# Transformer block with attention, product-key experts, gated mixer and feed-forward layer

A Trainium2 kernel in Tile, and a series of changes to it. Each change is traced through the code, then its result is given.

The kernel runs attention, an expert layer in `peer`, a mixer and a feed-forward layer in turn, and each phase opens its own SBUF and PSUM pools. Projections split fp32 operands into a high and a low part, and `mm3` accumulates three products in PSUM. In `queries`, sixteen query chunks each give 16 best subkeys per token, and the generator `level2`, advanced one step per chunk, combines a group of four chunks into the expert indices `self.ef` and the softmax weights `self.g` of two heads. `gates` spreads these weights into a DRAM table, while `more` computes Gelu activations ahead into 34 rotating `gel` slots, the first 20 activation tiles passing through DRAM. Dependences tracked on every tile order the engines, and the order of the Python code decides which write a read sees.

## The inputs

The reference program's inputs, by name, type and shape:

~~~text
x: float32 [1, 512, 1024]
norm1_g: float32 [1, 1024]
w_in: float32 [1, 1024, 3080]
b_forget: float32 [1, 8]
w_out: float32 [1, 1024, 1024]
norm2_g: float32 [1, 1024]
peer_wq: float32 [1, 1024, 2048]
peer_subkeys: float32 [1, 8, 2, 128, 128]
peer_u: float32 [1, 16384, 1024]
peer_v: float32 [1, 16384, 1024]
normf_g: float32 [1024]
c_2: float32 [1, 1024]
positions_2: int32 [1, 512]
ada_w_2: float32 [1, 1024, 6144]
ada_b_2: float32 [1, 6144]
norm_mix_g_2: float32 [1, 1024]
w_in_2: float32 [1, 1024, 9216]
conv_w_2: float32 [1, 3, 1024]
ret_w_out_2: float32 [1, 1024, 1024]
conv_w_out_2: float32 [1, 1024, 1024]
mix_w_out_2: float32 [1, 1024, 1024]
norm_ffn_g_2: float32 [1, 1024]
ffn_w_gate_2: float32 [1, 1024, 2816]
ffn_w_up_2: float32 [1, 1024, 2816]
ffn_w_down_2: float32 [1, 2816, 1024]
final_norm_g_2: float32 [1024]
~~~

## The kernel

This version passes the check below. Parts that the changes do not touch are left out, as marked.

~~~python
from contextlib import ExitStack, contextmanager
import numpy as np
import concourse.bass as bass
import concourse.tile as tile
from concourse import mybir
from concourse._compat import with_exitstack
F32 = mybir.dt.float32
F32R = mybir.dt.float32r
BF16 = mybir.dt.bfloat16
I32 = mybir.dt.int32
U32 = mybir.dt.uint32
AF = mybir.ActivationFunctionType
OP = mybir.AluOpType
AX = mybir.AxisListType
T = 512
D = 1024
KD = 8
NTB = 4
NH = 8
HD = 64
HB = 22
NEXP = 16384
EPS = 1e-6
NEG = -1e30
LOW = -3.0e38
FP16 = mybir.dt.float16
ND = 3
GT = ND * 128
GSCALE = 2.0 ** 14
LEAD = 34
FAR = 20
NA = 5
LQ = (3,)
LU = (3,)
MT = 3
PACE = 1.0
ME = 8
MG = 1
GB = 8
VT = 3
NROW = 3
CAND = [(a, 16 // (a + 1)) for a in range(16)]
NCAND = sum(n for _, n in CAND)
def f32(ap):
    return ap.bitcast(F32)
def some(ap, s):
    return ap.rearrange("p (b t) -> p b t", t=128)[:, s]
ALL = slice(0, 4)
HALF = (slice(0, 2), slice(2, 4))
TAIL = (slice(0, 4, 3), slice(1, 3))
class Stats:
    def __init__(self, b):
        self.b = b
        self.ps = b.bank("at", "st")
        self.sum = b.tmp.tile([128, T], F32, tag="sum", bufs=1, name="sum")
        self.first = True
    def add(self, k, x, s=ALL):
        b, nc = self.b, self.b.nc
        sq = self.sum if k == 0 else b.tmp.tile([128, T], F32, tag="sq", bufs=2, name="sq")
        nc.scalar.activation(some(sq, s), some(x, s), AF.Square)
        if 0 < k < KD - 1:
            nc.vector.tensor_tensor(some(self.sum, s), some(self.sum, s), some(sq, s), OP.add)
        if k >= KD - 2:
            src = sq if k == KD - 1 else self.sum
            for tb in range(NTB)[s]:
                nc.tensor.matmul(self.ps[:, tb:tb + 1], lhsT=src[:, tb * 128:tb * 128 + 128], rhs=b.mean_w,
                                 start=self.first, stop=k == KD - 1, skip_group_check=True)
                self.first = False
    def mean(self, s=ALL):
        return self.ps[:, s]
class Builder:
    def __init__(self, ctx, tc, a, out):
# ... lines 73 to 77 left out
        self.const = ep(tc.tile_pool(name="const", bufs=1))
        dram = ep(tc.tile_pool(name="dram", bufs=1, space=bass.MemoryType.DRAM))
        self.dr = {"negc": dram.tile([8, T], F32, name="negc_d"),
                   "gates": dram.tile([128, GT // 16, 128, 16], F32, name="gates_d"),
                   "gel": dram.tile([FAR, 128, GT], F32, name="gel_d")}
        self.big = ep(tc.tile_pool(name="big", bufs=1))
        self.w = ep(tc.tile_pool(name="w", bufs=3))
    @contextmanager
    def phase(self, name, slots, t2, banks, small=2):
        self.nt2, self.banks = t2, banks
        with ExitStack() as s:
            if slots:
                self.act = s.enter_context(self.tc.tile_pool(name="act" + name, bufs=slots, reuse_waits="tile"))
            self.tmp = s.enter_context(self.tc.tile_pool(name="tmp" + name, bufs=2, reuse_waits="tile"))
            self.small = s.enter_context(self.tc.tile_pool(name="small" + name, bufs=small, reuse_waits="tile"))
            self.psp = s.enter_context(self.tc.tile_pool(name="ps" + name, bufs=1, space=bass.MemoryType.PSUM, reuse_waits="tile"))
            yield
    def bank(self, tag, name, shape=(128, 512)):
        return self.psp.tile(list(shape), F32, tag=tag, bufs=self.banks[tag], name=name)
    def slot(self, shape, dt, name):
        return self.act.tile(shape, dt, tag="slot", name=name)
    def mm(self, name="mm"):
        return self.bank("mm", name)
    def t2(self, name, dt=F32, shape=(128, 512)):
        return self.tmp.tile(list(shape), dt, tag="t2", bufs=self.nt2, name=name)
    def wload(self, src, shape, low=None, to=None):
        nc = self.nc
        ws = self.w.tile(shape, F32, tag="ws", bufs=4, name="ws")
        nc.sync.dma_start(ws, src)
        wh, wl = to or (self.w.tile(shape, F32R, tag=n, bufs=3, name=n) for n in ("wh", "wl"))
        nc.scalar.activation(wh, ws, AF.Copy)
        (low or nc.vector).tensor_tensor(wl, ws, f32(wh), OP.subtract)
        return wh, wl
    def mm3(self, out, wh, wl, xh, xl, first, last):
        mm = self.nc.tensor.matmul
        mm(out, lhsT=wh, rhs=xh, start=first, stop=False)
        mm(out, lhsT=wh, rhs=xl, start=False, stop=False)
        mm(out, lhsT=wl, rhs=xh, start=False, stop=last)
    def proj_chunk(self, out, src, xh, xl, nk=KD, per=None, low=None):
        per = per or nk
        for k0 in range(0, nk, per):
            n = min(per, nk - k0)
            wh, wl = self.wload(src[:, k0:k0 + n, :], [128, n, 128], low)
            for k in range(n):
                self.mm3(out, wh[:, k], wl[:, k], xh[:, k0 + k], xl[:, k0 + k],
                         k0 + k == 0, k0 + k == nk - 1)
# ... lines 124 to 140 left out
    def split(self, hi, lo, src):
        self.nc.scalar.activation(hi, src, AF.Copy)
        self.nc.vector.tensor_tensor(lo, src, f32(hi), OP.subtract)
    def rsqrt(self, ms, name, eps=EPS):
        nc = self.nc
        v, w, y, t = (self.small.tile(list(ms.shape), F32, name=f"{name}{i}") for i in range(4))
        nc.vector.tensor_scalar(v, ms, float(eps), None, op0=OP.add)
        nc.vector.tensor_scalar(t.bitcast(I32), v.bitcast(I32), 1, None, op0=OP.logical_shift_right)
        nc.vector.tensor_scalar(y.bitcast(I32), t.bitcast(I32), -1.0, float(0x5F3759DF), op0=OP.mult, op1=OP.add)
        nc.vector.tensor_scalar(w, v, -0.5, None, op0=OP.mult)
        for _ in range(3):
            nc.vector.tensor_tensor(t, y, y, OP.mult)
            nc.vector.tensor_tensor(t, t, w, OP.mult)
            nc.vector.scalar_tensor_tensor(y, t, 1.5, y, op0=OP.add, op1=OP.mult)
        return y
    def spread(self, r, p=None):
        n = r.shape[1]
        if p is None:
            p = self.bank("at", "spread", (128, 4, 128))
        for i in range(n):
            self.nc.tensor.transpose(p[:, i], r[:, i:i + 1].to_broadcast([128, 128]), self.ident)
        return p[:, :n]
    def consts(self):
        nc, a, c = self.nc, self.a, self.const
        self.hT = self.big.tile([128, KD, T], F32, name="hT")
        self.xh = self.big.tile([128, KD, T], F32R, name="xh")
        self.xl = self.big.tile([128, KD, T], F32R, name="xl")
        self.xt = self.big.tile([128, D], F32, name="xt")
        self.mean_w = c.tile([128, 1], F32, name="mean_w")
        nc.vector.memset(self.mean_w, 1.0 / D)
        self.vec = c.tile([128, a["vecs"].shape[1]], F32, name="vec")
        nc.scalar.dma_start(self.vec, a["vecs"])
        self.ones1 = c.tile([128, 1], F32, name="ones1")
# ... lines 174 to 176 left out
    def consts2(self):
        nc, a, c = self.nc, self.a, self.const
        self.ident = c.tile([128, 128], F32, name="ident")
        nc.sync.dma_start(self.ident, a["k_ident"])
        tri = c.tile([128, 128], F32, name="tri")
        nc.sync.dma_start(tri, a["k_tri"])
        self.bf = c.tile([8, 1], F32, name="bf")
        nc.sync.dma_start(self.bf, a["b_forget"])
        self.identb = c.tile([128, 128], BF16, name="identb")
        nc.vector.tensor_copy(self.identb, self.ident)
        self.tri = c.tile([128, 128], BF16, name="trib")
        nc.vector.tensor_copy(self.tri, tri)
    def ada(self, j):
        nc, a = self.nc, self.a
        if j == 0:
            self.cs = self.const.tile([128, KD], F32, name="cs")
            nc.scalar.activation(self.cs, self.v["c"], AF.Silu)
            self.mod = self.const.tile([128, 48], F32, name="mod")
        acc = self.tmp.tile([128, D], F32, tag="fa", bufs=2, name="ada")
        for k in range(KD):
            w = self.w.tile([128, D], F32, tag="ws", bufs=4, name="ws")
            nc.sync.dma_start(w, a["ada_w"][j, k])
            f = self.cs[:, k:k + 1]
            if k == 0:
                nc.scalar.activation(acc, w, AF.Copy, scale=f)
            elif k < NA:
                nc.vector.scalar_tensor_tensor(acc, w, f, acc, op0=OP.mult, op1=OP.add)
            else:
                nc.scalar.activation(w, w, AF.Copy, scale=f)
                nc.gpsimd.tensor_tensor(acc, acc, w, OP.add)
        p = self.bank("pt", "adaps")
        for m in range(8):
# ... lines 209 to 212 left out
        if j == 5:
            self.gs = self.const.tile([128, 16], F32, name="gs")
# ... lines 215 to 217 left out
    def norm_split(self, s, g, r, shift=None, each=None, p=None):
        nc = self.nc
        rs = self.spread(r, p)
        for k in range(KD):
# ... lines 222 to 224 left out
            if shift is not None:
                nc.scalar.activation(xh, y, AF.Identity, bias=shift[:, k:k + 1])
                if k % 2:
                    nc.scalar.activation(y, y, AF.Identity, bias=shift[:, k:k + 1])
                else:
                    nc.vector.scalar_tensor_tensor(xl, y, shift[:, k:k + 1], f32(xh), op0=OP.add, op1=OP.subtract)
            else:
                nc.scalar.activation(xh, y, AF.Copy)
            if shift is None or k % 2:
                (nc.gpsimd if k % 2 else nc.vector).tensor_tensor(xl, y, f32(xh), OP.subtract)
            if each:
                each(k, y)
    def proj_halves(self, outs, srcs, mid):
        w = [self.wload(i, [128, KD, 128], self.nc.gpsimd) for i in srcs]
        for h in range(2):
            if h:
                mid()
            t = slice(256 * h, 256 * h + 256)
            for o, (wh, wl) in zip(outs, w):
                for k in range(KD):
                    self.mm3(o[:, t], wh[:, k], wl[:, k], self.xh[:, k, t], self.xl[:, k, t], k == 0, k == KD - 1)
    def attention(self):
# ... lines 247 to 252 left out
        r = self.const.tile([128, NTB], F32, name="r1")
# ... lines 254 to 257 left out
        for b in range(4):
# ... lines 259 to 263 left out
            if b == 3:
# ... lines 265 to 267 left out
                nc.vector.tensor_copy(r, self.rsqrt(st.mean(), "n1"))
            next(half[0])
        for _ in range(2):
            next(half[1])
        self.norm_split(ALL, g, r)
        for _ in half[1]:
# ... lines 274 to 277 left out
        p = self.mm("fg")
        self.proj_chunk(p, a["w_in_t"][16], xh, xl)
        self.forget(p)
        for c in range(8):
            ahead = self.qk(c + 1) if c < 7 else None
            self.heads(c, *qk, v, mh, ml)
            qk = ahead
            if 1 <= c <= 6:
                self.ada(c - 1)
        self.half1 = self.const.tile([128, 2], F32, name="half1")
        def after(h, st):
            r = self.rsqrt(st.mean(HALF[h]), "n2")
            if h == 0:
                self.norm_split(HALF[0], self.v["norm2_g"], r)
            else:
                nc.vector.tensor_copy(self.half1, r)
        self.resid(a["w_out"], mh, ml, ("mm", "mm"), after)
    def qk(self, c):
        nc, a, xh, xl = self.nc, self.a, self.xh, self.xl
        kind = c // 4
        ks, qh, ql = ([self.tmp.tile([128, T], F32R, tag=f"{n}{i}", name=n) for i in range(2)]
                      for n in ("ks", "qh", "ql"))
        p = self.mm("q")
        self.proj_chunk(p, a["w_in_t"][8 * kind + c % 4], xh, xl)
        for i in range(2):
            u = p[64 * i:64 * i + 64]
            nc.gpsimd.memset(f32(ql[i][64:128]), 0.0)
            nc.scalar.activation(qh[i][0:64], u, AF.Copy, scale=HD ** -0.5)
            nc.scalar.activation(qh[i][64:128], u, AF.Copy, scale=HD ** -0.5)
            nc.vector.scalar_tensor_tensor(ql[i][0:64], u, HD ** -0.5, f32(qh[i][0:64]),
                                           op0=OP.mult, op1=OP.subtract)
        p = self.mm("k")
        self.proj_chunk(p, a["w_in_t"][8 * kind + 4 + c % 4], xh, xl)
        for i in range(2):
            u = p[64 * i:64 * i + 64]
# ... lines 313 to 315 left out
    def heads(self, c, ks, qh, ql, v, mh, ml):
        nc, a = self.nc, self.a
        fox = c < 4
        den = self.small.tile([128, NTB, 2], F32, name="den")
        o = self.bank("o", "o", (128, NTB, 2, HD))
        bias = []
        for i in range(2):
            h = 2 * (c % 4) + i
            b = self.tmp.tile([128, T], F32, tag="bias", bufs=3, name="bias")
            if fox:
                nc.sync.dma_start(b, self.dr["negc"][h].partition_broadcast(128))
            else:
                nc.sync.dma_start(b, a["k_dil"][:, h])
            bias.append(b)
        for tb in range(NTB):
# ... lines 331 to 333 left out
            for i in range(2):
# ... lines 335 to 337 left out
                if fox:
                    nc.tensor.matmul(s[:, t], lhsT=self.identb, rhs=self.tri, start=False, stop=True)
                b = bias[i][:, :n] if fox else bias[i][:, 512 - n:]
                e = self.tmp.tile([128, T], F32, tag="e", bufs=4, name="e")
                m = self.small.tile([128, 1], F32, tag="m", bufs=4, name="m")
                nc.vector.tensor_tensor_reduce(e[:, :n], s[:, :n], b, scale=-1.0, scalar=3.0e38,
                                               op0=OP.add, op1=OP.min, accum_out=m)
                nc.scalar.activation(e[:, :n], e[:, :n], AF.Exp, bias=m, scale=-1.0, accum_out=den[:, tb, i:i + 1])
                pt = self.bank("pt", "pt", (128, 4, 128))
                for sb in range(tb + 1):
                    nc.tensor.transpose(pt[:, sb], e[:, sb * 128:sb * 128 + 128], self.ident)
                pts = self.tmp.tile([128, 4, 128], F32, tag="pts", bufs=3, name="pts")
                if i:
                    nc.vector.tensor_copy(pts[:, :tb + 1], pt[:, :tb + 1])
                else:
                    nc.scalar.activation(pts[:, :tb + 1], pt[:, :tb + 1], AF.Copy)
                for sb in range(tb + 1):
# ... lines 355 to 357 left out
        rd = self.small.tile([128, NTB, 2], F32, name="rd")
        nc.vector.reciprocal(rd, den)
        mix = self.tmp.tile([128, NTB, 2, HD], F32, tag="mix", bufs=1, name="mix")
        nc.vector.tensor_tensor(mix, o, rd[:, :, :, None].to_broadcast([128, NTB, 2, HD]), OP.mult)
        p = self.bank("pt", "mt")
        for tb in range(NTB):
            nc.tensor.transpose(p[:, tb * 128:tb * 128 + 128], mix[:, tb].rearrange("p i d -> p (i d)"), self.ident)
        self.split(mh[:, c], ml[:, c], p)
    def resid(self, w, xh, xl, tags, after, gate=None):
        nc = self.nc
        st = Stats(self)
        def add(m, p, t, s):
            h = self.hT[:, m, t]
            if gate is None:
                nc.vector.tensor_tensor(h, p[:, t], h, OP.add)
            else:
                nc.vector.scalar_tensor_tensor(h, p[:, t], gate[:, m:m + 1], h, op0=OP.mult, op1=OP.add)
            st.add(m, self.hT[:, m], s)
        n = KD - len(tags)
        for m in range(n):
            p = self.mm("res")
            self.proj_chunk(p, w[m], xh, xl)
            add(m, p, slice(0, T), ALL)
        keep = self.slot([128, KD - n, 2, KD, 128], F32R, "wlast")
# ... lines 382 to 391 left out
    def forget(self, p):
        nc = self.nc
        f1, f2 = (self.tmp.tile([8, 2, T], F32, tag="fa", bufs=2, name="fg") for _ in range(2))
        z, m, e, u = f1[:, 0], f1[:, 1], f2[:, 0], f2[:, 1]
        nc.vector.tensor_scalar(z, p[0:8], self.bf, None, op0=OP.add)
        nc.vector.scalar_tensor_tensor(m, z, -1.0, z, op0=OP.mult, op1=OP.min)
        nc.scalar.activation(e, m, AF.Exp)
        nc.vector.tensor_scalar(u, e, 1.0, None, op0=OP.add)
        nc.vector.tensor_scalar(m, u, 1.0, None, op0=OP.subtract)
        nc.vector.tensor_tensor(e, e, m, OP.subtract)
        nc.vector.reciprocal(m, u)
        nc.vector.tensor_tensor(e, e, m, OP.mult)
        nc.scalar.activation(m, u, AF.Ln)
        nc.vector.tensor_tensor(e, e, m, OP.add)
        nc.vector.scalar_tensor_tensor(e, z, 0.0, e, op0=OP.min, op1=OP.subtract)
        nc.vector.memset(z, 1.0)
        nc.vector.tensor_tensor_scan(u, z, e, 0.0, op0=OP.mult, op1=OP.add)
        nc.vector.tensor_scalar(z, u, -1.0, None, op0=OP.mult)
        nc.scalar.dma_start(self.dr["negc"], z)
    def queries(self):
# ... lines 412 to 414 left out
        def xt(k, y):
            if k % 4 == 0:
                xp[0] = self.bank("at", "xt")
            nc.tensor.transpose(xp[0][:, k % 4 * 128:k % 4 * 128 + 128], y[:, 1], self.ident)
            if k % 4 == 3:
                nc.scalar.activation(self.xt[:, k // 4 * 512:k // 4 * 512 + 512], xp[0], AF.Copy)
        self.ef = self.big2.tile([128, NTB, 8, 16], F32, name="ef")
        self.g = self.big2.tile([128, NTB, 8, 16], F32, name="g")
        pend = None
        for c in range(16):
            if c % 4 == 0:
                tv = self.small.tile([128, 4, NTB, 16], F32, name="tv")
                ti = self.small.tile([128, 4, NTB, 16], U32, name="ti")
            if c == 0:
                ps = [self.mm("q") for _ in range(3)]
                self.proj_halves(ps, [a["wq"][i] for i in range(3)],
                                 lambda: self.norm_split(HALF[1], self.v["norm2_g"], self.half1, each=xt))
            if c < 3:
                p = ps[c]
            else:
                p = self.mm("q")
                self.proj_chunk(p, a["wq"][c], xh, xl, low=nc.vector if c % 4 in LQ else nc.gpsimd)
            q = self.t2("qc")
            nc.scalar.activation(q, p, AF.Copy)
            sk = self.tmp.tile([128, 128], F32, tag="sk", bufs=3, name="sk")
            nc.sync.dma_start(sk, a["subkeys"][c])
            s = self.bank("at", "sp", (128, 4, 128))
            for tb in range(NTB):
                nc.tensor.matmul(s[:, tb], lhsT=q[:, tb * 128:tb * 128 + 128], rhs=sk,
                                 start=True, stop=True)
            sc = self.tmp.tile([128, 4, 128], F32, tag="sc", bufs=3, name="sc")
            nc.scalar.activation(sc, s, AF.Copy)
            for tb in range(NTB):
                self.top16(sc[:, tb], tv[:, c % 4, tb], ti[:, c % 4, tb])
            self.more(nc.vector if c % 4 in LU else nc.gpsimd)
            if pend is not None:
                next(pend, None)
            if c % 4 == 3:
                pend = self.level2(c // 4, tv, ti)
        for _ in pend:
            for _ in range(MT):
                self.more(nc.gpsimd)
    def level2(self, grp, tv, ti):
        nc = self.nc
        tf = self.small.tile([128, 4, NTB, 16], F32, name="tf")
        nc.scalar.activation(tf, ti, AF.Copy)
        v = tv.rearrange("p (h q) t k -> p h q t k", q=2)
        x = tf.rearrange("p (h q) t k -> p h q t k", q=2)
        x1 = self.small.tile([128, 2, NTB, 16], F32, name="x1")
        nc.scalar.activation(x1, x[:, :, 0], AF.Copy, scale=128.0)
        cand = self.small.tile([128, 2, NTB, NCAND], F32, name="cand")
        cidx = self.small.tile([128, 2, NTB, NCAND], F32, name="cidx")
        o = 0
        for i, n in CAND:
            sh = [128, 2, NTB, n]
            nc.vector.tensor_tensor(cand[:, :, :, o:o + n], v[:, :, 1, :, 0:n],
                                    v[:, :, 0, :, i:i + 1].to_broadcast(sh), OP.add)
            nc.gpsimd.tensor_tensor(cidx[:, :, :, o:o + n], x[:, :, 1, :, 0:n],
                                    x1[:, :, :, i:i + 1].to_broadcast(sh), OP.add)
            o += n
        yield
        cv = self.small.tile([128, 2, NTB, 16], F32, name="cv")
        ci = self.small.tile([128, 2, NTB, 16], U32, name="ci")
        cf = self.small.tile([128, 2, NTB, 16], FP16, name="cf")
        for h in range(2):
            for tb in range(NTB):
                self.top16(cand[:, h, tb], cv[:, h, tb], ci[:, h, tb])
            nc.scalar.activation(cf[:, h], ci[:, h], AF.Copy)
        e = self.small.tile([128, 2, NTB, 16], F32, name="ex")
        nc.vector.tensor_tensor(e, cv, cv[:, :, :, 0:1].to_broadcast([128, 2, NTB, 16]), OP.subtract)
        nc.scalar.activation(e, e, AF.Exp)
        yield
        for h in range(2):
            for tb in range(NTB):
                oh = self.tmp.tile([128, NCAND, 16], FP16, tag="oh", bufs=3, name="oh")
                nc.vector.tensor_tensor(oh, self.iotac, cf[:, h, tb, None, :].to_broadcast([128, NCAND, 16]),
                                        OP.is_equal)
                ov = self.tmp.tile([128, NCAND, 16], F32, tag="ov", bufs=2, name="ov")
                (nc.vector if grp == 3 and tb % 2 else nc.gpsimd).tensor_tensor(ov, oh, cidx[:, h, tb, :, None].to_broadcast([128, NCAND, 16]), OP.mult)
                nc.vector.tensor_reduce(self.ef[:, tb, 2 * grp + h], ov.rearrange("p c k -> p k c"),
                                        axis=AX.X, op=OP.add)
            if h == 0:
                yield
        z = self.small.tile([128, 2, NTB], F32, name="z")
        nc.vector.tensor_reduce(z, e, axis=AX.X, op=OP.add)
        nc.vector.reciprocal(z, z)
        nc.vector.tensor_tensor(self.g[:, :, 2 * grp:2 * grp + 2].rearrange("p t h k -> p h t k"), e,
                                z[:, :, :, None].to_broadcast([128, 2, NTB, 16]), OP.mult)
    def top16(self, s, v, i):
        nc = self.nc
        n = s.shape[-1]
        nc.vector.max(v[:, 0:8], s)
        nc.vector.max_index(i[:, 0:8], v[:, 0:8], s)
        r = self.small.tile([128, 128], F32, tag="rest", bufs=2, name="rest")
        nc.vector.match_replace(r[:, :n], v[:, 0:8], s, LOW)
        nc.vector.max(v[:, 8:16], r[:, :n])
        nc.vector.max_index(i[:, 8:16], v[:, 8:16], r[:, :n])
    def gates(self):
        nc = self.nc
        eu = self.small.tile([128, NTB, 128], U32, bufs=1, name="eu")
        nc.vector.tensor_copy(eu, self.ef.rearrange("p t h k -> p t (h k)"))
        self.eidx = self.big2.tile([128, 128], U32, name="eidx")
        nc.vector.tensor_copy(self.eidx, eu[:, NTB - 1])
        self.gt = self.big2.tile([128, 128], F32, name="gt")
        nc.vector.tensor_copy(self.gt, self.g[:, NTB - 1].rearrange("p h k -> p (h k)"))
        iu = self.small.tile([128, 2, ND, 128], U32, bufs=1, name="iu")
        nc.vector.tensor_scalar(iu[:, 0], eu[:, :ND], 7, None, op0=OP.logical_shift_right)
        nc.vector.tensor_scalar(iu[:, 1], eu[:, :ND], 127, None, op0=OP.bitwise_and)
        iff = self.small.tile([128, 2, ND, 128], F32, bufs=1, name="iff")
        nc.vector.tensor_copy(iff, iu)
        iT = [self.small.tile([128, GT], FP16, bufs=1, name=f"iT{j}") for j in range(2)]
        gT = [self.small.tile([128, GT], FP16, bufs=1, name=f"gT{j}") for j in range(2)]
        for j in range(3):
            p = self.bank("at", "it")
            for tb in range(ND):
                src = iff[:, j, tb] if j < 2 else self.g[:, tb].rearrange("p h k -> p (h k)")
                nc.tensor.transpose(p[:, tb * 128:tb * 128 + 128], src, self.ident)
            if j < 2:
                nc.scalar.activation(iT[j], p[:, :GT], AF.Copy)
            else:
                nc.scalar.activation(gT[0], p[:, :GT], AF.Copy, scale=GSCALE)
                nc.vector.scalar_tensor_tensor(gT[1], p[:, :GT], GSCALE, gT[0], op0=OP.mult, op1=OP.subtract)
        for c in range(GT // 16):
            gs = self.tmp.tile([128, 128, 16], F32, tag="gs", bufs=2, name="gst")
            for q in range(2):
                t0 = 16 * c + 8 * q
                o = [self.tmp.tile([128, 128, 8], FP16, tag=f"o{j}", name=f"o{j}") for j in range(4)]
                def bc(x):
                    return x[:, None, t0:t0 + 8].to_broadcast([128, 128, 8])
                nc.vector.tensor_tensor(o[0], self.iota8, bc(iT[0]), OP.is_equal)
                nc.vector.tensor_tensor(o[1], self.iota8, bc(iT[1]), OP.is_equal)
                nc.vector.tensor_tensor(o[2], o[1], bc(gT[0]), OP.mult)
                nc.gpsimd.tensor_tensor(o[3], o[1], bc(gT[1]), OP.mult)
                for w in range(2):
                    p = self.bank("g", "gp", (128, 4, 128))
                    for t in range(4):
                        i = 4 * w + t
                        nc.tensor.matmul(p[:, t], lhsT=o[0][:, :, i], rhs=o[2][:, :, i], start=True, stop=False)
                        nc.tensor.matmul(p[:, t], lhsT=o[0][:, :, i], rhs=o[3][:, :, i], start=False, stop=True)
                    nc.scalar.activation(gs[:, :, 8 * q + 4 * w:8 * q + 4 * w + 4],
                                         p.rearrange("p t i -> p i t"), AF.Copy, scale=1.0 / GSCALE)
            nc.sync.dma_start(self.gd[:, c], gs)
            if c % MG == 0:
                self.more()
    def more(self, low=None):
        i = self.un
        if i - FAR >= min(128, self.vn + LEAD):
            return
        self.un += 1
        j = i - FAR if i >= FAR else 128 - FAR + i
        h = self.gel.tile([128, GT], F32, tag="gel", bufs=LEAD, name="gel")
        if i < 128:
            self.upart(j, h, low)
        if i < FAR:
            self.nc.sync.dma_start(self.dr["gel"][i], h)
            return
        if i >= 128:
            self.nc.sync.dma_start(h, self.dr["gel"][i - 128])
        self.hid[j] = h
    def upart(self, j, h, low):
        nc = self.nc
        wh, wl = self.wload(self.a["u_blk"][j], [128, KD, 128], low)
        p = self.pu.tile([128, GT], F32, tag="u", bufs=2, name="up")
        for k in range(KD):
            self.mm3(p, wh[:, k], wl[:, k], self.xh[:, k, :GT], self.xl[:, k, :GT], k == 0, k == KD - 1)
        nc.scalar.activation(h, p, AF.Gelu)
    def vprep(self, j, low):
        nc = self.nc
        if j % GB == 0:
            self.gr = self.tmp.tile([128, GT // 16, GB, 16], F32, tag="gr", bufs=2, name="gr")
# ... lines 585 to 588 left out
        ah = self.tmp.tile([128, GT], F32R, tag="ah", bufs=VT, name="ah")
        al = self.tmp.tile([128, GT], F32R, tag="al", bufs=VT, name="al")
        self.split(ah, al, w)
        vh, vl = self.wload(self.a["v_blk"][j], [128, D], low)
        return j, ah, al, vh, vl
    def vmul(self, tb, q, j, ah, al, vh, vl):
        mm = self.nc.tensor.matmul
        t = slice(tb * 128, tb * 128 + 128)
        d = slice(q * 512, q * 512 + 512)
        o = self.oacc[2 * tb + q]
        mm(o, lhsT=ah[:, t], rhs=vh[:, d], start=j == 0, stop=False)
        mm(o, lhsT=ah[:, t], rhs=vl[:, d], start=False, stop=False)
        mm(o, lhsT=al[:, t], rhs=vh[:, d], start=False, stop=j == 127)
    def row(self, table, j):
        u = self.tmp.tile([128, D], F32, tag="row", bufs=NROW, name="row")
        self.nc.gpsimd.indirect_dma_start(out=u, out_offset=None, in_=self.a[table],
                                          in_offset=bass.IndirectOffsetOnAxis(ap=self.eidx[:, j:j + 1], axis=0))
        return u
    def gather_step(self, i):
        nc = self.nc
        if i == 0:
            self.hg = self.small.tile([128, 128], F32, bufs=1, name="hg")
            self.wg = self.small.tile([128, 128], F32, bufs=1, name="wg")
            self.acc = self.tmp.tile([128, D], F32, tag="acc", bufs=1, name="acc")
        if i < 128:
            u = self.row("peer_u", i)
            scr = self.tmp.tile([128, D], BF16, tag="scr", bufs=1, name="scr")
            nc.vector.tensor_tensor_reduce(scr, u, self.xt, scale=1.0, scalar=0.0,
                                           op0=OP.mult, op1=OP.add, accum_out=self.hg[:, i:i + 1])
            return
        j = i - 128
        if j == 0:
            nc.scalar.activation(self.wg, self.hg, AF.Gelu)
            nc.vector.tensor_tensor(self.wg, self.wg, self.gt, OP.mult)
        u = self.row("peer_v", j)
        if j == 0:
            nc.vector.tensor_scalar(self.acc, u, self.wg[:, 0:1], None, op0=OP.mult)
        else:
            nc.vector.scalar_tensor_tensor(self.acc, u, self.wg[:, j:j + 1], self.acc, op0=OP.mult, op1=OP.add)
    def back(self, tb, q, src):
        nc = self.nc
        p = self.pu.tile([128, 4, 128], F32, tag="u", bufs=2, name="bk")
        for j in range(4):
            nc.tensor.transpose(p[:, j], src[:, j * 128:j * 128 + 128], self.ident)
        h = self.hT[:, 4 * q:4 * q + 4, tb * 128:tb * 128 + 128]
        nc.vector.tensor_tensor(h, p, h, OP.add)
        sq = self.tmp.tile([128, 4, 128], F32, tag="row", bufs=NROW, name="sqt")
        nc.scalar.activation(sq, h, AF.Square)
        for j in range(4):
            k = 4 * q + j
            nc.tensor.matmul(self.st4[:, tb], lhsT=sq[:, j], rhs=self.gw[:, k], start=k == 0, stop=k == 7)
    def between(self, s, p):
        nc = self.nc
        v = self.small.tile([128, 2, 2], F32, name="v4")
        nc.vector.tensor_scalar(v[:, 0], self.st4[:, s, 0], EPS, None, op0=OP.add)
        nc.vector.scalar_tensor_tensor(v[:, 1], v[:, 0], EPS, self.st4[:, s, 1], op0=OP.mult, op1=OP.add)
        r = self.rsqrt(v, "n3", 0.0)
        nc.vector.tensor_copy(self.r1[:, s], r[:, 0])
        if p is None:
            nc.vector.tensor_copy(self.half1, r[:, 1])
        else:
            self.norm_split(s, self.gg, r[:, 1], self.mod[:, 0:8], p=p)
    def peer(self):
# ... lines 652 to 654 left out
        with ExitStack() as s:
            self.gd = self.dr["gates"]
            self.big2 = s.enter_context(tc.tile_pool(name="big2", bufs=1, reuse_waits="tile"))
            self.gel = s.enter_context(tc.tile_pool(name="gel", bufs=1, reuse_waits="tile"))
            self.pu = s.enter_context(tc.tile_pool(name="pu", bufs=1, space=bass.MemoryType.PSUM, reuse_waits="tile"))
            with self.phase("q", 0, 4, {"mm": 3, "at": 3}):
                self.iotac = self.small.tile([128, NCAND, 16], FP16, bufs=1, name="iotac")
                nc.gpsimd.iota(self.iotac, pattern=[[1, NCAND], [0, 16]], base=0, channel_multiplier=0,
                               allow_small_or_imprecise_dtypes=True)
                self.queries()
            with self.phase("g", 0, 1, {"at": 2, "g": 4}):
                self.iota8 = self.small.tile([128, 128, 8], FP16, bufs=1, name="iota8")
                nc.gpsimd.iota(self.iota8, pattern=[[1, 128], [0, 8]], base=0, channel_multiplier=0,
                               allow_small_or_imprecise_dtypes=True)
                self.gates()
            with self.phase("e", 0, 2, {"acc": 6}):
                self.oacc = [self.bank("acc", f"oacc{i}") for i in range(6)]
                last = []
                for _ in range(ME):
                    self.more(nc.gpsimd)
                done, spent, total = 0, 0, 256 - self.un
                with tc.manual_schedule(engines={mybir.EngineType.Pool}):
                    for j in range(128):
                        ahead = min(128, self.un)
                        self.more(nc.gpsimd)
                        ahead = min(128, self.un) - ahead
                        x = self.vprep(j, None if ahead else nc.gpsimd)
                        if j < 128 - VT:
                            for i in range(6):
                                self.vmul(i // 2, i % 2, *x)
                        else:
                            last.append(x)
                        self.vn = j + 1
                        spent += 1 + ahead
                        while done < (256 if j == 127 else min(256, 256 * PACE * spent / total)):
                            self.gather_step(done)
                            done += 1
                self.gw = self.small.tile([128, KD, 2], F32, bufs=1, name="gw")
                nc.vector.memset(self.gw, 1.0 / D)
                gf = self.v["normf_g"]
                nc.vector.tensor_tensor(self.gw[:, :, 1], self.gw[:, :, 1], gf, OP.mult)
                nc.vector.tensor_tensor(self.gw[:, :, 1], self.gw[:, :, 1], gf, OP.mult)
                self.gg = self.const.tile([128, KD], F32, name="gg")
                nc.vector.tensor_tensor(self.gg, gf, self.gs[:, 0:8], OP.mult)
                self.r1 = self.const.tile([128, NTB], F32, name="rn")
                for tb in range(ND):
                    for q in range(2):
                        for x in last:
                            self.vmul(tb, q, *x)
                        o = self.tmp.tile([128, 512], F32, tag="row", bufs=NROW, name="oev")
                        if q:
                            nc.vector.tensor_copy(o, self.oacc[2 * tb + q])
                        else:
                            nc.scalar.activation(o, self.oacc[2 * tb + q], AF.Copy)
                        if tb == q == 0:
# ... lines 710 to 717 left out
    def rope_tables(self):
# ... lines 719 to 729 left out
        for dst, turn, add in ((self.sin, 0.0, 0.0), (self.cos, 0.25, np.pi / 2)):
# ... lines 731 to 739 left out
            nc.vector.tensor_scalar(r, r, float(np.float32(add)), float(np.float32(np.pi)),
                                    op0=OP.add, op1=OP.min)
            nc.vector.tensor_scalar(r, r, -float(np.float32(np.pi)), None, op0=OP.max)
            nc.scalar.activation(dst, r, AF.Sin)
        nc.vector.tensor_scalar(self.sin[0:64], self.sin[0:64], -1.0, None, op0=OP.mult)
    def mixer(self):
# ... lines 746 to 771 left out
        for m in range(8):
            sg = []
            for i, (sec, wt, ih, il) in enumerate(((7, "ret_w_out", zh, zl), (8, "conv_w_out", ch, cl))):
                p = self.mm("gate")
                self.proj_chunk(p, a["w2_t"][sec - (sec > 2), m], xh, xl)
                s = self.t2("sig")
                nc.scalar.activation(s, p, AF.Sigmoid)
                p = self.mm("ya")
                self.proj_chunk(p, a[wt][m], ih, il)
                if i == 0:
                    nc.vector.tensor_tensor(mg[:, m], p, s, OP.mult)
                else:
                    nc.vector.tensor_tensor(s, p, s, OP.mult)
                    nc.vector.tensor_tensor(mg[:, m], mg[:, m], s, OP.add)
# ... lines 786 to 789 left out
        def after(h, st):
            r = self.rsqrt(st.mean(HALF[h]), "n4")
            if h == 0:
                self.norm_split(HALF[0], self.gs[:, 8:16], r, self.mod[:, 24:32])
            else:
                nc.vector.tensor_copy(self.half1, r)
        self.resid(a["mix_w_out"], mh, ml, ("mm",) * 2, after, gate=self.mod[:, 16:24])
    def ffn(self):
# ... lines 798 to 804 left out
        for m in range(HB):
            if m < 2:
                p = first[2 * m]
            else:
                p = self.mm("fg")
                self.proj_chunk(p, a["ffn_gate"][m], xh, xl)
            s = self.t2("sg")
            nc.scalar.activation(s, p, AF.Silu)
            if m == 0:
                p = first[1]
            else:
                p = self.mm("fu")
                self.proj_chunk(p, a["ffn_up"][m], xh, xl)
            f = self.t2("f")
            nc.vector.tensor_tensor(f, p, s, OP.mult)
            self.split(fh[m // 8][:, m % 8], fl[m // 8][:, m % 8], f)
        st = Stats(self)
        def add(m, p, t, s):
            h = self.hT[:, m, t]
            nc.vector.scalar_tensor_tensor(h, p[:, t], self.mod[:, 40 + m:41 + m], h, op0=OP.mult, op1=OP.add)
            st.add(m, self.hT[:, m], s)
        for m in range(KD):
            p = self.mm("fd")
            ws = []
            for i in range(3):
                n = min(8, HB - 8 * i)
                wh, wl = self.wload(a["ffn_down"][m][:, 8 * i:8 * i + n, :], [128, n, 128])
                ws += [(wh[:, k], wl[:, k], fh[i][:, k], fl[i][:, k]) for k in range(n)]
# ... lines 833 to 851 left out
    def ret_head(self, h, xh, xl, v, zh, zl):
        nc, a = self.nc, self.a
        qk = []
        for sec in range(2):
# ... lines 856 to 860 left out
            q = self.tmp.tile([128, T], F32, tag="rq", bufs=3, name="rq")
# ... lines 862 to 865 left out
        dec = self.tmp.tile([128, T], F32, tag="dec", name="dec")
        nc.sync.dma_start(dec, a["k_decay"][h])
        sc = self.tmp.tile([128, 1280], F32, tag="rsc", bufs=1, name="rsc")
# ... lines 869 to 880 left out
        st = self.small.tile([128, 4, 6], F32, name="st")
        mv = self.small.tile([128, 4, 2], F32, name="mv")
# ... lines 883 to 899 left out
    def conv_chunk(self, m, xh, xl, ch, cl):
# ... lines 901 to 907 left out
        u = self.tmp.tile([128, T + 2], F32, tag="u", name="uu")
# ... lines 909 to 921 left out
def body(ctx, tc, a, out):
    b = Builder(ctx, tc, a, out)
    b.consts()
    with b.phase("a", 3, 2, {"at": 2, "mm": 2, "o": 2, "pt": 2}):
        b.attention()
    b.peer()
    with b.phase("s", 5, 3, {"at": 2, "pt": 1, "o": 1, "mm": 4}):
        b.mixer()
    with b.phase("f", 6, 5, {"at": 2, "mm": 4}):
        b.ffn()
def cols(w):
    k, n = w.shape
    return np.ascontiguousarray(w.reshape(k // 128, 128, n // 128, 128).transpose(2, 1, 0, 3))
def rows(w):
    n = w.shape[1]
    return np.ascontiguousarray(w.reshape(4, 2, 128, n // 512, 512).transpose(3, 0, 2, 1, 4))
def part(v):
    return np.ascontiguousarray(v.reshape(-1, 128).T)
# ... lines 940 to 992 left out
def kernel(**inputs):
# ... lines 994 to 999 left out
    for n, v in arrays.items():
        feed[f"in_{n}"] = v
        a[n] = nc.dram_tensor(f"in_{n}", v.shape, mybir.dt.from_np(v.dtype), kind="ExternalInput").ap()
    out = nc.dram_tensor("out_0", (128, KD, T), F32, kind="ExternalOutput").ap()
# ... lines 1004 to 1009 left out
~~~

## The check

Each version is built for the chip and then run in the instruction-level simulator with its race detector on. The run must end, and the outputs must be finite and agree with the reference within bounds. A version can fail by a data race (a PSUM bank conflict among them), a semaphore race, a deadlock, NaN or inf, wrong values, a read of memory that it has not written, or a refusal by the build. The simulator fills memory that was never written with NaN and refuses most reads of bytes that still belong to an earlier tile. Tile gives a tile its slot at its first write; tiles of one tag take their slots in the order in which the code first writes them, while other ready work may be reordered; a deadlock over slots is found when the kernel is built.

## Change 1, to the kernel above

~~~diff
--- before.py
+++ after.py
@@ -32,7 +32,7 @@
 NA = 5
 LQ = (3,)
 LU = (3,)
-MT = 3
+MT = 2
 PACE = 1.0
 ME = 8
 MG = 1
@@ -451,6 +451,15 @@
                 next(pend, None)
             if c % 4 == 3:
                 pend = self.level2(c // 4, tv, ti)
+        for _ in range(2):
+            next(pend)
+            for _ in range(MT):
+                self.more(nc.gpsimd)
+        nc.scalar.activation(self.g, self.g, AF.Exp)
+        z = self.small.tile([128, NTB, 8], F32, name="z")
+        nc.vector.tensor_reduce(z, self.g, axis=AX.X, op=OP.add)
+        nc.vector.reciprocal(z, z)
+        nc.vector.tensor_tensor(self.g, self.g, z[:, :, :, None].to_broadcast([128, NTB, 8, 16]), OP.mult)
         for _ in pend:
             for _ in range(MT):
                 self.more(nc.gpsimd)
@@ -480,9 +489,8 @@
             for tb in range(NTB):
                 self.top16(cand[:, h, tb], cv[:, h, tb], ci[:, h, tb])
             nc.scalar.activation(cf[:, h], ci[:, h], AF.Copy)
-        e = self.small.tile([128, 2, NTB, 16], F32, name="ex")
+        e = self.g[:, :, 2 * grp:2 * grp + 2].rearrange("p t h k -> p h t k")
         nc.vector.tensor_tensor(e, cv, cv[:, :, :, 0:1].to_broadcast([128, 2, NTB, 16]), OP.subtract)
-        nc.scalar.activation(e, e, AF.Exp)
         yield
         for h in range(2):
             for tb in range(NTB):
@@ -495,11 +503,6 @@
                                         axis=AX.X, op=OP.add)
             if h == 0:
                 yield
-        z = self.small.tile([128, 2, NTB], F32, name="z")
-        nc.vector.tensor_reduce(z, e, axis=AX.X, op=OP.add)
-        nc.vector.reciprocal(z, z)
-        nc.vector.tensor_tensor(self.g[:, :, 2 * grp:2 * grp + 2].rearrange("p t h k -> p h t k"), e,
-                                z[:, :, :, None].to_broadcast([128, 2, NTB, 16]), OP.mult)
     def top16(self, s, v, i):
         nc = self.nc
         n = s.shape[-1]
~~~

The change has level2 write shifted scores straight into self.g, and moves the exponential and normalization into one pass over all of self.g near the end of queries, with MT lowered to 2. Two things are to be checked: whether every head's slice of self.g holds its shifted scores before that pass reads it, and whether the altered number of self.more calls still fills self.hid before vprep needs it.

`level2` has three `yield` lines. Step 1 fills `cand` and `cidx`; step 2 writes the subtraction into `e`, the view `self.g[:, :, 2 * grp:2 * grp + 2]`; steps 3 and 4 write only `oh`, `ov` and `self.ef`. Groups 0, 1 and 2 are created at c = 3, 7 and 11, so `next(pend, None)` runs their step 2 at c = 5, 9 and 13. Group 3 is created at c = 15, and `for _ in range(2)` carries it through step 2. All eight head slices are therefore written before `nc.scalar.activation(self.g, self.g, AF.Exp)`. `z` then sums 16 entries per token block and head, and no later step writes `self.g`.

`self.more` is called 16 times in the c loop, 2 × 2 times before the pass and 2 times at the one remaining yield. `gates` adds 24 and `ME` adds 8, which makes 54. At `vn` = 0 the guard stops at i = 54, so `un` reaches exactly 54: 20 tiles sent to DRAM and entries 0 to 33 of `self.hid`. Iteration j ≥ 1 adds entry j + 33 until entry 127, always ahead of `vprep(j)`.

Verdict: it passes the check.

Result: the version passed the check.

## Change 2, on top of change 1

~~~diff
--- before.py
+++ after.py
@@ -32,7 +32,7 @@
 NA = 5
 LQ = (3,)
 LU = (3,)
-MT = 2
+MT = 3
 PACE = 1.0
 ME = 8
 MG = 1
@@ -451,15 +451,14 @@
                 next(pend, None)
             if c % 4 == 3:
                 pend = self.level2(c // 4, tv, ti)
-        for _ in range(2):
-            next(pend)
-            for _ in range(MT):
-                self.more(nc.gpsimd)
+        next(pend)
         nc.scalar.activation(self.g, self.g, AF.Exp)
         z = self.small.tile([128, NTB, 8], F32, name="z")
         nc.vector.tensor_reduce(z, self.g, axis=AX.X, op=OP.add)
         nc.vector.reciprocal(z, z)
         nc.vector.tensor_tensor(self.g, self.g, z[:, :, :, None].to_broadcast([128, NTB, 8, 16]), OP.mult)
+        for _ in range(MT):
+            self.more(nc.gpsimd)
         for _ in pend:
             for _ in range(MT):
                 self.more(nc.gpsimd)
@@ -557,8 +556,7 @@
                     nc.scalar.activation(gs[:, :, 8 * q + 4 * w:8 * q + 4 * w + 4],
                                          p.rearrange("p t i -> p i t"), AF.Copy, scale=1.0 / GSCALE)
             nc.sync.dma_start(self.gd[:, c], gs)
-            if c % MG == 0:
-                self.more()
+            self.more()
     def more(self, low=None):
         i = self.un
         if i - FAR >= min(128, self.vn + LEAD):
~~~

The change advances pend once instead of twice before the Exp and normalization of self.g, moves the self.more calls after them, sets MT to 3 and drops the MG test in gates. Two things are to be checked: whether the last group's slices of self.g are written before the Exp reads them, and whether the new count of self.more calls keeps the gel tiles within their slots.

`pend` after the c loop is group 3, created at c = 15 and not yet advanced. The single `next(pend)` stops at the first `yield`, where only `tf`, `x1`, `cand` and `cidx` have been written. The subtraction into `e`, which for grp = 3 is `self.g[:, :, 6:8]`, lies after that yield. Groups 0 to 2 wrote heads 0 to 5 at c = 5, 9 and 13. `nc.scalar.activation(self.g, self.g, AF.Exp)` reads all eight heads, so 4 × 2 × 16 floats per partition have no earlier write. `self.g` comes from `big2`, opened after phase "a" closed, so those bytes are an earlier tile's or were never written, and the read is illegal.

A second fault follows later: step 2 puts plain shifted scores into heads 6 and 7 after the pass, and nothing exponentiates them. A chip would give wrong weights there.

The `self.more` calls number 16 + 3 + 2 × 3 = 25, then 24 in `gates` (`MG` was 1) and 8. The guard refuses every call from i = 54 at `vn` = 0, so 34 live `gel` tiles fit `LEAD`. The run breaks at the Exp of `self.g`.

Verdict: it reads memory that it has not written, or goes out of bounds.

Result: the version read memory that it had not written, or went out of bounds.

~~~text
RuntimeError: Attempt to read data for sbuf tensor g_2954 (id: 508) accessed memory that's potentially conflicting with
  - mixh_467 (line 98, id: 66)
~~~

## Change 3, on top of change 1

~~~diff
--- before.py
+++ after.py
@@ -503,6 +503,11 @@
                                         axis=AX.X, op=OP.add)
             if h == 0:
                 yield
+        z = self.small.tile([128, 2, NTB], F32, name="z")
+        nc.vector.tensor_reduce(z, e, axis=AX.X, op=OP.add)
+        nc.vector.reciprocal(z, z)
+        nc.vector.tensor_tensor(self.g[:, :, 2 * grp:2 * grp + 2].rearrange("p t h k -> p h t k"), e,
+                                z[:, :, :, None].to_broadcast([128, 2, NTB, 16]), OP.mult)
     def top16(self, s, v, i):
         nc = self.nc
         n = s.shape[-1]
~~~

The change puts a per-group sum, reciprocal and multiply back at the end of level2, acting on e, now a view of self.g, while the single pass in queries stays. Two things are to be checked: whether each group's slice of self.g holds the values its z should sum when that code runs, and whether self.g finally equals the softmax after both normalizations.

`e` is the view of `self.g` that step 2 of `level2` fills with scores minus the largest, so entry 0 of each head is 0 and the others are at most 0. The restored lines run in step 4. For groups 0, 1 and 2 that is the `next(pend, None)` at c = 7, 11 and 15, all before the Exp pass, which stands after the c loop. There `z` sums shifted scores, not exponentials, and the multiply replaces each score s by s/S, with S the negative sum. The entries become fractions from 0 up, and the best candidate keeps 0.

The pass then exponentiates these fractions and normalizes them. All weights of heads 0 to 5 come from exponents between 0 and 1, and the best candidate, with exp(0) = 1, gets the smallest. Group 3 differs: its step 4 runs in `for _ in pend` after the pass, when its weights already sum to 1, so `z` is 1 up to rounding and heads 6 and 7 stay right.

`gates` reads six heads of eight with nearly flat, reversed weights, so the expert output is wrong.

Verdict: it gives wrong values.

Result: the version gave wrong values.

~~~text
output 0 (1, 512, 1024): relative error 1.331e-01 (under 2e-2 is asked for); farthest at (0, 190, 604): 10.703633308410645 for 25.256885528564453
~~~
